# Order of the mLSTM convolution's ScalarE steps (first tap, SiLU, attention work) in the layer-0 slot loop

A Trainium2 kernel in raw Bass, reviewed for correctness before it was run.

## The reference

~~~python
import math
import jax
import jax.numpy as jnp
from jax import lax
import numpy as np
D_MODEL = 1024
BATCH = 1
SEQ = 512
DEPTH = 2
RMS_EPS = 1e-6
ROPE_THETA = 500000.0
HEAD_DIM = 64
ROPE_DIMS = HEAD_DIM // 4
Q_BLOCK = 128
NEG_INF = -1e30
MLSTM_HEADS = 4
MLSTM_HEAD_DIM = D_MODEL // 2 // MLSTM_HEADS
MLSTM_W = MLSTM_HEADS * MLSTM_HEAD_DIM
MLSTM_CHUNK = 64
CONV_WIDTH = 4
DIFF_HEADS = 4
DIFF_HEAD_DIM = D_MODEL // 2 // DIFF_HEADS // 2
DIFF_W = DIFF_HEADS * 2 * DIFF_HEAD_DIM
NSA_HEADS = D_MODEL // HEAD_DIM
NSA_KV_HEADS = 4
NSA_HEAD_DIM = HEAD_DIM
NSA_Q_W = NSA_HEADS * NSA_HEAD_DIM
NSA_KV_W = NSA_KV_HEADS * NSA_HEAD_DIM
CMP_BLOCK = 32
CMP_STRIDE = 16
CMP_HIDDEN = 256
SEL_BLOCK = 64
N_SEL = 6
N_LOCAL = 2
WINDOW = 256
NSA_Q_BLOCK = 32
FORCE_SCORE = 1e4
FFN_HIDDEN = -(-8 * D_MODEL // (3 * 256)) * 256
EVEN_SPLITS = (2 * MLSTM_W, MLSTM_W, MLSTM_W, MLSTM_HEADS, MLSTM_HEADS, DIFF_W, DIFF_W, DIFF_W)
ODD_SPLITS = (NSA_Q_W,) + (NSA_KV_W,) * 6 + (3 * NSA_HEADS,)
kernel_name = "hybrid_mlstm_diffattn_nsa_swiglu"
def rmsnorm(x, g):
    xf = x.astype(jnp.float32)
    y = xf * lax.rsqrt(jnp.mean(xf * xf, axis=-1, keepdims=True) + RMS_EPS)
    return (y * g.astype(jnp.float32)).astype(x.dtype)
def split_cols(t, sizes):
    return jnp.split(t, np.cumsum(sizes)[:-1].tolist(), axis=-1)
def partial_rope(x, pos):
    half = ROPE_DIMS // 2
    inv_freq = ROPE_THETA ** (-jnp.arange(half, dtype=jnp.float32) / half)
    ang = pos.astype(jnp.float32)[:, None] * inv_freq[None, :]
    cos = jnp.cos(ang)[:, None, :]
    sin = jnp.sin(ang)[:, None, :]
    xr = x[..., :ROPE_DIMS].astype(jnp.float32)
    x1, x2 = xr[..., :half], xr[..., half:]
    rot = jnp.concatenate([x1 * cos - x2 * sin, x2 * cos + x1 * sin], axis=-1)
    return jnp.concatenate([rot.astype(x.dtype), x[..., ROPE_DIMS:]], axis=-1)
def causal_depthwise_conv(x, w):
    c = x.shape[-1]
    return lax.conv_general_dilated(
        x, w[:, None, :].astype(x.dtype), window_strides=(1,),
        padding=[(CONV_WIDTH - 1, 0)], dimension_numbers=("NWC", "WIO", "NWC"),
        feature_group_count=c)
def mlstm_chunkwise(q, k, v, log_i, log_f):
    B, H, S, dk = q.shape
    dv = v.shape[-1]
    L = MLSTM_CHUNK
    nc = S // L
    f32 = jnp.float32
    chunk = lambda t: jnp.moveaxis(t.astype(f32).reshape(B, H, nc, L, *t.shape[3:]), 2, 0)
    qc = chunk(q)
    kc = chunk(k) * (dk ** -0.5)
    vc = chunk(v)
    ic = chunk(log_i)
    bc = jnp.cumsum(chunk(log_f), axis=-1)
    causal = jnp.tril(jnp.ones((L, L), dtype=bool))
    def step(carry, inp):
        C, n, m = carry
        qt, kt, vt, bt, it = inp
        logw = jnp.where(causal, bt[..., :, None] - bt[..., None, :] + it[..., None, :], -jnp.inf)
        inter = bt + m[..., None]
        m_t = jnp.maximum(inter, jnp.max(logw, axis=-1))
        w_intra = jnp.exp(logw - m_t[..., None])
        w_inter = jnp.exp(inter - m_t)
        s = jnp.einsum('bhtd,bhsd->bhts', qt, kt) * w_intra
        num = jnp.einsum('bhts,bhsv->bhtv', s, vt) + w_inter[..., None] * jnp.einsum('bhvd,bhtd->bhtv', C, qt)
        den = jnp.sum(s, axis=-1) + w_inter * jnp.einsum('bhd,bhtd->bht', n, qt)
        h = num / jnp.maximum(jnp.abs(den), jnp.exp(-m_t))[..., None]
        b_last = bt[..., -1]
        g = b_last[..., None] - bt + it
        m_new = jnp.maximum(b_last + m, jnp.max(g, axis=-1))
        wk = jnp.exp(g - m_new[..., None])
        decay = jnp.exp(b_last + m - m_new)
        C_new = decay[..., None, None] * C + jnp.einsum('bhs,bhsv,bhsd->bhvd', wk, vt, kt)
        n_new = decay[..., None] * n + jnp.einsum('bhs,bhsd->bhd', wk, kt)
        return (C_new, n_new, m_new), h
    init = (jnp.zeros((B, H, dv, dk), f32), jnp.zeros((B, H, dk), f32), jnp.zeros((B, H), f32))
    _, hs = lax.scan(step, init, (qc, kc, vc, bc, ic))
    return hs.transpose(1, 0, 3, 2, 4).reshape(B, S, H, dv)
def diff_attention(q, k, v, lam):
    B, S, H, _, dk = q.shape
    nq = S // Q_BLOCK
    qb = jnp.moveaxis(q.reshape(B, nq, Q_BLOCK, H, 2, dk), 1, 0)
    kpos = jnp.arange(S)
    scale = dk ** -0.5
    def block(args):
        qi, start = args
        s = jnp.einsum('bqhjd,bkhjd->bhjqk', qi, k).astype(jnp.float32) * scale
        qpos = start + jnp.arange(Q_BLOCK)
        s = jnp.where(kpos[None, :] <= qpos[:, None], s, -jnp.inf)
        p = jax.nn.softmax(s, axis=-1)
        a = p[:, :, 0] - lam * p[:, :, 1]
        return jnp.einsum('bhqk,bkhv->bqhv', a.astype(v.dtype), v)
    out = lax.map(block, (qb, jnp.arange(nq) * Q_BLOCK))
    return jnp.moveaxis(out, 0, 1).reshape(B, S, H, v.shape[-1])
def mlstm_diff_mixer(y, pos, layer_idx, w_in, conv_w, b_igate, b_fgate, mlstm_norm,
                     lam_q1, lam_k1, lam_q2, lam_k2, diff_norm, w_out):
    B, S, _ = y.shape
    qk_m, v_m, o_m, i_pre, f_pre, q_d, k_d, v_d = split_cols(y @ w_in, EVEN_SPLITS)
    qk_m = jax.nn.silu(causal_depthwise_conv(qk_m, conv_w))
    q_m, k_m = jnp.split(qk_m, 2, axis=-1)
    heads = lambda t: t.reshape(B, S, MLSTM_HEADS, MLSTM_HEAD_DIM).transpose(0, 2, 1, 3)
    log_i = (i_pre + b_igate).astype(jnp.float32).transpose(0, 2, 1)
    log_f = jax.nn.log_sigmoid((f_pre + b_fgate).astype(jnp.float32)).transpose(0, 2, 1)
    h_m = mlstm_chunkwise(heads(q_m), heads(k_m), heads(v_m), log_i, log_f)
    h_m = rmsnorm(h_m, mlstm_norm).astype(y.dtype) * jax.nn.sigmoid(o_m).reshape(B, S, MLSTM_HEADS, MLSTM_HEAD_DIM)
    qd = partial_rope(q_d.reshape(B, S, 2 * DIFF_HEADS, DIFF_HEAD_DIM), pos).reshape(B, S, DIFF_HEADS, 2, DIFF_HEAD_DIM)
    kd = partial_rope(k_d.reshape(B, S, 2 * DIFF_HEADS, DIFF_HEAD_DIM), pos).reshape(B, S, DIFF_HEADS, 2, DIFF_HEAD_DIM)
    vd = v_d.reshape(B, S, DIFF_HEADS, 2 * DIFF_HEAD_DIM)
    lam_init = 0.8 - 0.6 * math.exp(-0.3 * layer_idx)
    lam = (jnp.exp(jnp.sum(lam_q1.astype(jnp.float32) * lam_k1.astype(jnp.float32)))
           - jnp.exp(jnp.sum(lam_q2.astype(jnp.float32) * lam_k2.astype(jnp.float32))) + lam_init)
    o_d = diff_attention(qd, kd, vd, lam)
    o_d = rmsnorm(o_d, diff_norm) * (1.0 - lam_init)
    mixed = jnp.concatenate([h_m.reshape(B, S, MLSTM_W), o_d.reshape(B, S, DIFF_W)], axis=-1)
    return mixed @ w_out
def compress_blocks(kv, pos_emb, w1, w2):
    B, S, G, d = kv.shape
    r = CMP_BLOCK // CMP_STRIDE
    n_chunks = S // CMP_STRIDE
    n_cmp = n_chunks - r + 1
    ch = kv.reshape(B, n_chunks, CMP_STRIDE, G, d)
    blocks = jnp.concatenate([ch[:, j:j + n_cmp] for j in range(r)], axis=2)
    blocks = blocks + pos_emb[None, None, :, None, :]
    flat = blocks.transpose(0, 1, 3, 2, 4).reshape(B, n_cmp, G, CMP_BLOCK * d)
    return jax.nn.silu(flat @ w1) @ w2
def selection_cover(seq):
    r = CMP_BLOCK // CMP_STRIDE
    n_cmp = seq // CMP_STRIDE - r + 1
    n_blk = seq // SEL_BLOCK
    cs = np.arange(n_cmp) * CMP_STRIDE
    bs = np.arange(n_blk) * SEL_BLOCK
    inter = np.minimum(cs[:, None] + CMP_BLOCK, bs[None, :] + SEL_BLOCK) - np.maximum(cs[:, None], bs[None, :])
    return jnp.asarray(np.clip(inter, 0, None) / CMP_BLOCK, dtype=jnp.float32)
def nsa_mixer(y, pos, w_in, cmp_pos_k, cmp_w1_k, cmp_w2_k, cmp_pos_v, cmp_w1_v, cmp_w2_v, b_gate, w_out):
    B, S, _ = y.shape
    G, HPG, d = NSA_KV_HEADS, NSA_HEADS // NSA_KV_HEADS, NSA_HEAD_DIM
    scale = d ** -0.5
    q, k_c, v_c, k_s, v_s, k_w, v_w, gate_pre = split_cols(y @ w_in, ODD_SPLITS)
    kvh = lambda t: t.reshape(B, S, G, d)
    q = q.reshape(B, S, NSA_HEADS, d)
    q_rot = partial_rope(q, pos)
    kc = compress_blocks(kvh(k_c), cmp_pos_k, cmp_w1_k, cmp_w2_k)
    vc = compress_blocks(kvh(v_c), cmp_pos_v, cmp_w1_v, cmp_w2_v)
    n_cmp = kc.shape[1]
    cmp_end = jnp.arange(n_cmp) * CMP_STRIDE + (CMP_BLOCK - 1)
    n_blk = S // SEL_BLOCK
    n_sel = min(N_SEL, n_blk)
    cover = selection_cover(S)
    k_blocks = partial_rope(kvh(k_s), pos).reshape(B, n_blk, SEL_BLOCK, G, d).transpose(0, 3, 1, 2, 4)
    v_blocks = kvh(v_s).reshape(B, n_blk, SEL_BLOCK, G, d).transpose(0, 3, 1, 2, 4)
    pad = ((0, 0), (WINDOW, 0), (0, 0), (0, 0))
    kw_pad = jnp.pad(partial_rope(kvh(k_w), pos), pad)
    vw_pad = jnp.pad(kvh(v_w), pad)
    gates = jax.nn.sigmoid(gate_pre.reshape(B, S, NSA_HEADS, 3) + b_gate).reshape(B, S, G, HPG, 3)
    bi = jnp.arange(B)[:, None, None, None]
    gi = jnp.arange(G)[None, :, None, None]
    jb = jnp.arange(n_blk)
    nq = S // NSA_Q_BLOCK
    Qb = NSA_Q_BLOCK
    to_blocks = lambda t: jnp.moveaxis(t.reshape(B, nq, Qb, G, HPG, t.shape[-1]), 1, 0)
    def block(args):
        qp, qr, g, start = args
        qpos = start + jnp.arange(Qb)
        s_c = jnp.einsum('bqghd,bngd->bghqn', qp, kc).astype(jnp.float32) * scale
        vis_c = cmp_end[None, :] <= qpos[:, None]
        p_c = jax.nn.softmax(jnp.where(vis_c, s_c, NEG_INF), axis=-1) * vis_c
        o_c = jnp.einsum('bghqn,bngd->bqghd', p_c.astype(vc.dtype), vc)
        imp = jnp.einsum('bghqn,nj->bgqj', p_c, cover)
        rel = (qpos // SEL_BLOCK)[:, None] - jb[None, :]
        forced = (jb[None, :] == 0) | ((rel >= 0) & (rel < N_LOCAL))
        score = jnp.where(rel >= 0, jnp.where(forced, FORCE_SCORE, imp), -1.0)
        _, idx = lax.top_k(score, n_sel)
        k_g = k_blocks[bi, gi, idx].reshape(B, G, Qb, n_sel * SEL_BLOCK, d)
        v_g = v_blocks[bi, gi, idx].reshape(B, G, Qb, n_sel * SEL_BLOCK, d)
        kp = (idx[..., None] * SEL_BLOCK + jnp.arange(SEL_BLOCK)).reshape(B, G, Qb, n_sel * SEL_BLOCK)
        mask_s = (kp <= qpos[None, None, :, None])[:, :, None]
        s_s = jnp.einsum('bqghd,bgqmd->bghqm', qr, k_g).astype(jnp.float32) * scale
        p_s = jax.nn.softmax(jnp.where(mask_s, s_s, NEG_INF), axis=-1)
        o_s = jnp.einsum('bghqm,bgqmd->bqghd', p_s.astype(v_g.dtype), v_g)
        kwin = lax.dynamic_slice_in_dim(kw_pad, start, WINDOW + Qb, axis=1)
        vwin = lax.dynamic_slice_in_dim(vw_pad, start, WINDOW + Qb, axis=1)
        kp_w = start - WINDOW + jnp.arange(WINDOW + Qb)
        dist = qpos[:, None] - kp_w[None, :]
        mask_w = (dist >= 0) & (dist < WINDOW) & (kp_w[None, :] >= 0)
        s_w = jnp.einsum('bqghd,bkgd->bghqk', qr, kwin).astype(jnp.float32) * scale
        p_w = jax.nn.softmax(jnp.where(mask_w, s_w, NEG_INF), axis=-1)
        o_w = jnp.einsum('bghqk,bkgd->bqghd', p_w.astype(vwin.dtype), vwin)
        return g[..., 0:1] * o_c + g[..., 1:2] * o_s + g[..., 2:3] * o_w
    out = lax.map(block, (to_blocks(q), to_blocks(q_rot), to_blocks(gates), jnp.arange(nq) * Qb))
    return jnp.moveaxis(out, 0, 1).reshape(B, S, NSA_Q_W) @ w_out
def swiglu_ffn(h, norm_g, w_gate, w_up, w_down):
    y = rmsnorm(h, norm_g)
    return (jax.nn.silu(y @ w_gate) * (y @ w_up)) @ w_down
def setup_inputs(seed: int = 0) -> dict:
    key = jax.random.key(seed)
    keys = iter(jax.random.split(key, 64))
    nrm = lambda shape, s: jax.random.normal(next(keys), shape, jnp.float32) * s
    gain = lambda shape: 1.0 + nrm(shape, 0.02)
    D = D_MODEL
    p0 = sum(EVEN_SPLITS)
    p1 = sum(ODD_SPLITS)
    d = NSA_HEAD_DIM
    return {
        "x": nrm((BATCH, SEQ, D), 1.0),
        "l0_mix_norm": gain((D,)),
        "l0_w_in": nrm((D, p0), D ** -0.5),
        "l0_conv_w": nrm((CONV_WIDTH, 2 * MLSTM_W), CONV_WIDTH ** -0.5),
        "l0_b_igate": nrm((MLSTM_HEADS,), 0.1),
        "l0_b_fgate": 3.0 + nrm((MLSTM_HEADS,), 0.5),
        "l0_mlstm_norm": gain((MLSTM_HEADS, MLSTM_HEAD_DIM)),
        "l0_lam_q1": nrm((DIFF_HEAD_DIM,), 0.1),
        "l0_lam_k1": nrm((DIFF_HEAD_DIM,), 0.1),
        "l0_lam_q2": nrm((DIFF_HEAD_DIM,), 0.1),
        "l0_lam_k2": nrm((DIFF_HEAD_DIM,), 0.1),
        "l0_diff_norm": gain((DIFF_HEADS, 2 * DIFF_HEAD_DIM)),
        "l0_w_out": nrm((MLSTM_W + DIFF_W, D), (MLSTM_W + DIFF_W) ** -0.5),
        "l0_ffn_norm": gain((D,)),
        "l0_w_gate": nrm((D, FFN_HIDDEN), D ** -0.5),
        "l0_w_up": nrm((D, FFN_HIDDEN), D ** -0.5),
        "l0_w_down": nrm((FFN_HIDDEN, D), FFN_HIDDEN ** -0.5),
        "l1_mix_norm": gain((D,)),
        "l1_w_in": nrm((D, p1), D ** -0.5),
        "l1_cmp_pos_k": nrm((CMP_BLOCK, d), 0.02),
        "l1_cmp_w1_k": nrm((CMP_BLOCK * d, CMP_HIDDEN), (CMP_BLOCK * d) ** -0.5),
        "l1_cmp_w2_k": nrm((CMP_HIDDEN, d), CMP_HIDDEN ** -0.5),
        "l1_cmp_pos_v": nrm((CMP_BLOCK, d), 0.02),
        "l1_cmp_w1_v": nrm((CMP_BLOCK * d, CMP_HIDDEN), (CMP_BLOCK * d) ** -0.5),
        "l1_cmp_w2_v": nrm((CMP_HIDDEN, d), CMP_HIDDEN ** -0.5),
        "l1_b_gate": nrm((NSA_HEADS, 3), 0.1),
        "l1_w_out": nrm((NSA_Q_W, D), NSA_Q_W ** -0.5),
        "l1_ffn_norm": gain((D,)),
        "l1_w_gate": nrm((D, FFN_HIDDEN), D ** -0.5),
        "l1_w_up": nrm((D, FFN_HIDDEN), D ** -0.5),
        "l1_w_down": nrm((FFN_HIDDEN, D), FFN_HIDDEN ** -0.5),
        "final_norm": gain((D,)),
    }
def reference(x, l0_mix_norm, l0_w_in, l0_conv_w, l0_b_igate, l0_b_fgate, l0_mlstm_norm,
              l0_lam_q1, l0_lam_k1, l0_lam_q2, l0_lam_k2, l0_diff_norm, l0_w_out,
              l0_ffn_norm, l0_w_gate, l0_w_up, l0_w_down,
              l1_mix_norm, l1_w_in, l1_cmp_pos_k, l1_cmp_w1_k, l1_cmp_w2_k,
              l1_cmp_pos_v, l1_cmp_w1_v, l1_cmp_w2_v, l1_b_gate, l1_w_out,
              l1_ffn_norm, l1_w_gate, l1_w_up, l1_w_down, final_norm):
    pos = jnp.arange(x.shape[1], dtype=jnp.int32)
    mix_norms = (l0_mix_norm, l1_mix_norm)
    mix_params = (
        (l0_w_in, l0_conv_w, l0_b_igate, l0_b_fgate, l0_mlstm_norm,
         l0_lam_q1, l0_lam_k1, l0_lam_q2, l0_lam_k2, l0_diff_norm, l0_w_out),
        (l1_w_in, l1_cmp_pos_k, l1_cmp_w1_k, l1_cmp_w2_k,
         l1_cmp_pos_v, l1_cmp_w1_v, l1_cmp_w2_v, l1_b_gate, l1_w_out),
    )
    ffn_params = (
        (l0_ffn_norm, l0_w_gate, l0_w_up, l0_w_down),
        (l1_ffn_norm, l1_w_gate, l1_w_up, l1_w_down),
    )
    h = x
    for layer in range(DEPTH):
        y = rmsnorm(h, mix_norms[layer])
        if layer % 2 == 0:
            h = h + mlstm_diff_mixer(y, pos, layer, *mix_params[layer])
        else:
            h = h + nsa_mixer(y, pos, *mix_params[layer])
        h = h + swiglu_ffn(h, *ffn_params[layer])
    return rmsnorm(h, final_norm)
_drawn_inputs = setup_inputs
def setup_inputs(seed=0):
    import zlib
    import numpy as np
    out = dict(_drawn_inputs(seed))
    spreads = {}
    factors = {'l0_b_igate': 64.0,
     'l0_mlstm_norm': 7.226,
     'l0_lam_k1': 97.92,
     'l0_lam_q2': 6.933,
     'l0_lam_k2': 8.0,
     'l0_diff_norm': 4.838,
     'l0_ffn_norm': 3.962,
     'l1_mix_norm': 8.0,
     'l1_cmp_pos_k': 8.0,
     'l1_cmp_pos_v': 63.36,
     'l1_b_gate': 5.958,
     'l1_ffn_norm': 14.546,
     'final_norm': 24.435,
     'l0_lam_q1': 12.935}
    for name, (base, spread) in spreads.items():
        noise = np.random.default_rng([zlib.crc32(name.encode()), seed]).standard_normal(out[name].shape)
        drawn = base * np.exp(spread * noise) if base else spread * noise
        out[name] = jnp.asarray(drawn.astype(out[name].dtype))
    for name, factor in factors.items():
        out[name] = (out[name] * factor).astype(out[name].dtype)
    return out
~~~

## The kernel before

This version failed with a data race:

~~~text
RaceCondition: Single-core race (core 0)
READ(work2_65) without proper synchronization with prior op WRITE(work2_65) which is Activation instruction #139, but this READ is only synchronized with Activation instructions through #135.
Prior Instruction I-5712 : ACT Activation wait:S[bank_free1]>=9 out=[dt.float32@work2_65_set:[[516, 128], [1, 512]]] in=[dt.float32@work0_63_set+3:[[516, 128], [1, 512]], 0, dt.float32@feature_params_50_set+65:[[112, 128], [1, 1]], 0] func=ActivationFunctionType.Copy  update:S[conv_first]++1
Current Instruction I-5723 : ACT Activation wait:S[conv]>=3 out=[dt.float32@qk_m_89_set:[[4096, 128], [1, 512]]] in=[dt.float32@work2_65_set:[[516, 128], [1, 512]], 0, 1, 0] func=ActivationFunctionType.Silu  update:S[qk_done]++1
~~~

Parts that the change does not touch are left out, as marked.

~~~python
from contextlib import ExitStack
import concourse.bass as bass
from concourse import mybir
ALU = mybir.AluOpType
ACT = mybir.ActivationFunctionType
AX = mybir.AxisListType
F32 = mybir.dt.float32
F32R = mybir.dt.float32r
P = 128
D = 1024
T = 512
KT = D // P
TT = T // P
FFN = 2816
HT = FFN // P
HALF = HT // 2
EPS = 1e-6
BIG = 1e30
GROUPS, HEADS, HD = 4, 16, 64
NSEL = 6
NCMP, CPAD = 31, 32
CHUNKS = 16
CCOLS = GROUPS * NCMP
LAM_INIT = 0.2
UNIT = HALF * P
VMW = 4 * (P + 1)
MIXED = 9
RAW, SPL = 4, 2
ABANKS = 4
C_CONV, C_MLN, C_DFN, C_POSK, C_POSV, PROWS = 40, 72, 76, 80, 96, 112
GAIN = [0, 8, 16, 24, 32]
K_IDENT, K_ONES, K_ROPEC, K_ROPES, K_CAUSAL, K_WIN = 0, 128, 256, 768, 1280, 1792
K_CADD, K_VIS, K_TRI, K_SEL, K_KLT, K_SA, K_SB, K_HALF, K_END = 2176, 2304, 2336, 2464, 2976, 3040, 3048, 3056, 3088
# ... lines 34 to 76 left out
UNIT_LIST = (L0_UNITS + run("WO0", 8) + run("UP0", 2 * HT) + run("DN0", 16) + L1_UNITS
             + run("WO1", 8) + run("UP1", 2 * HT) + run("DN1", 16))
UNITS = len(UNIT_LIST)
AT = {unit: u for u, unit in enumerate(UNIT_LIST)}
FIRST = {name: AT[name, 0] for name, _ in UNIT_LIST}
WIDTH = {"IF": KT * 8, "GT": KT * 48, "DN0": UNIT, "DN1": UNIT}
# ... lines 83 to 88 left out
TILES = ([("X", b) for b in range(8)] + [("PAR", 0)]
# ... lines 90 to 97 left out
SLOTS = 20
SLOT0 = AT["QD", 0]
DECAY_AT = (9, 17, 21, 25)
# ... lines 101 to 122 left out
BANK = plan_banks()
SWAP = [i + 8 if i < 8 else i - 8 if i < 16 else i for i in range(32)]
SET_ORDER = [(3, 1), (2, 1), (2, 0), (3, 0), (1, 1), (1, 0), (0, 1), (0, 0)]
NSETS = TT * 2 * HEADS
DUP_AT = [("KS", 1), ("KW", 0), ("KW", 1), ("Q", 0)]
CMP_FIRST = {("VC", 1): 0, ("KS", 0): 1, ("KS", 1): 4, ("KW", 0): 7, ("KW", 1): 10, ("Q", 0): 13, ("Q", 1): 16,
# ... lines 129 to 149 left out
def trunk(nc, A, consts, out):
    with ExitStack() as ctx:
# ... lines 152 to 158 left out
        def S(name):
            if name not in sems:
                sems[name] = ctx.enter_context(nc.semaphore(name))
# ... lines 162 to 241 left out
        abank = [ctx.enter_context(nc.psum_tensor(f"acc{b}", [P, T], F32)) for b in range(ABANKS)]
        aux = ctx.enter_context(nc.psum_tensor("aux", [P, 4, T], F32))
# ... lines 244 to 246 left out
        FIN = [[abank[2], abank[3]], [aux[:, 2, :], aux[:, 3, :]], [abank[1], aux[:, 1, :]], [abank[2], abank[3]]]
        TR = abank[2][:, 0:P]
        OUT = [abank[3][:, :], aux[:, 2, :]]
# ... lines 250 to 831 left out
        def _(act):
# ... lines 833 to 887 left out
                    if name == "VM":
                        act.wait_ge(S("negM_rows"), 4)
                        act.activation(nmb[:, tcol(3)], aux[:, 0, :], ACT.Copy).then_inc(S("negM_taken"), 1)
                elif name == "IF":
                    act.wait_ge(S("f_pre"), 1)
                    act.activation(grow[0:4, 0:T], fpre, ACT.Abs).then_inc(S("f_soft"), 1)
                    act.wait_ge(S("f_soft"), 1)
                    act.activation(grow[0:4, 0:T], grow[0:4, 0:T], ACT.Exp, scale=-1.0).then_inc(S("f_soft"), 1)
                    act.wait_ge(S("f_soft"), 2)
                    act.activation(grow[0:4, 0:T], grow[0:4, 0:T], ACT.Ln, bias=1.0).then_inc(S("f_soft"), 1)
                elif name == "VM" and j == 1:
                    act.wait_ge(S("lam_sums"), 2)
                    act.activation(lame, lams, ACT.Exp).then_inc(S("lam_exps"), 1)
                elif name == "VM" and j == 2:
                    act.wait_ge(S("u_col"), 1)
                    act.activation(em2col, aux[:, 0, 16:32], ACT.Exp, scale=2.0).then_inc(S("exp_negm"), 1)
                    for h in range(3):
                        act.wait_ge(S("negM_rows"), h + 1)
                        act.activation(nmb[:, tcol(h)], aux[:, 1 + h, :], ACT.Copy).then_inc(S("negM_taken"), 1)
                elif name in ("WO0", "WO1"):
                    n = 1 + 2 * int(name[2])
                    if name == "WO0":
                        wait_taken(act, (name, j))
                        norm_y(n, j)
                        if j == 7:
                            split_high(act, u + SPL)
                        square(n, j)
                        return
                    if j == 7:
                        wait_unit(act, u)
                        for m in range(3):
                            norm_y(n, m)
                        split_high(act, u + SPL)
                    wait_taken(act, (name, j))
                    square(n, j)
                    if j == 7:
                        for m in range(3, KT):
                            norm_y(n, m)
                elif name == "KC" and j == 0:
                    norm_rows(2)
                elif name in ("Q", "KS", "KW", "VC"):
                    if (name, j) == ("Q", 3):
                        act.wait_ge(S("hidden_turned"), 1)
                        act.activation(hid.rearrange("p (k g n) -> p k g n", k=2, n=CPAD)[:, :, :, 0:NCMP],
                                       aux[:, 3, 0:256].rearrange("p (k m) -> p k m", m=P)[:, :, 0:CCOLS]
                                       .rearrange("p k (g n) -> p k g n", n=NCMP), ACT.Copy).then_inc(S("hidden_in"), 1)
                    if (name, j) == ("Q", 4):
                        act.wait_ge(S("kc_product"), 1)
                        act.activation(kcd, ps(("KCD", 0))[:, 0:P], ACT.Copy).then_inc(bank_free(("KCD", 0)), 1)
                    for e in cmp_entries((name, j)):
                        cmp_high(e)
                    if (name, j) in DUP_AT:
                        duplicate_keys(DUP_AT.index((name, j)))
                elif name in ("C1K", "C1V") and j == 3:
                    wait_unit(act, u)
                    act.activation(hrow[0:CCOLS, col(name == "C1V", 256)], aux[0:CCOLS, 2, 0:256], ACT.Silu)\
                       .then_inc(S("hidden_taken"), 1)
                    if name == "C1V":
                        cmp_exp(0)
                elif name == "VSW":
                    if j == 0:
                        act.wait_ge(S("hidden_turned"), 2)
                        act.wait_ge(S("v_hidden_zero"), 2)
                        for hc in range(2):
                            turned = aux[:, 3, hc * P:hc * P + CCOLS].rearrange("p (g n) -> p g n", n=NCMP)
                            act.activation(vhid[hc].rearrange("p (g h n) -> p g h n", h=4, n=CPAD)[:, :, :, 0:NCMP],
                                           turned.unsqueeze(2).to_broadcast([P, GROUPS, 4, NCMP]), ACT.Copy)\
                               .then_inc(S("hidden_in"), 1)
                    if j == 1:
                        act.wait_ge(S("gates_added"), 1)
                        act.activation(gates, gates, ACT.Sigmoid).then_inc(S("gates"), 1)
                    if j == 3:
                        wait_unit(act, u)
                        for i in (0, 2):
                            taken_scaled(vsw[:, tcol(i)], (name, i), i)
                    if j >= 1:
                        cmp_take(j - 1)
                    if j < 3:
                        cmp_exp(j + 1)
            def duplicate_keys(k):
                r = 8 + k
                act.wait_ge(S("rope_done"), 3 * r + 3)
                dst = ksd if k < 2 else kwd
                for g in range(2):
                    for half in range(2):
                        o = act.activation(dst[64 * half:64 * half + 64, tcol(2 * (k % 2) + g)],
                                           tmp[r % 2][64 * g:64 * g + 64, 0:T], ACT.Copy)
                o.then_inc(S("dup_done"), 1)
            def cmp_exp(i):
                act.wait_ge(S("c_shifted"), i + 1)
                act.activation(tmp[i % 2][:, 0:T], tmp[i % 2][:, 0:T], ACT.Exp, scale=HD ** -0.5)\
                   .then_inc(S("c_exp"), 1)
            def cmp_take(i):
                act.wait_ge(S("c_turned"), i + 1)
                act.activation(cT[i], aux[:, 2, :], ACT.Copy).then_inc(S("c_probsT"), 1)
            def cmp_high(e):
                v, c = e // CHUNKS, e % CHUNKS
                if c == 0:
                    wait_taken(act, (("KC", "VC")[v], 0))
                    wait_taken(act, (("KC", "VC")[v], 1))
                if v and c % 4 == 0:
                    wait_unit(act, AT["C1K", c // 4])
                act.activation(kph[:, c * CCOLS:(c + 1) * CCOLS].rearrange("p (g n) -> p g n", n=NCMP),
                               cmp_view(v, c), ACT.Identity,
                               bias=par[:, C_POSK + e:C_POSK + e + 1]).then_inc(S("cmp_high"), 1)
            def ffn_post(layer, t, c, it=0):
                n, per = HT * layer + t, 2
                if c == 0:
                    wait_taken(act, (f"UP{layer}", 2 * t), it, 1)
                    act.activation(tmp[2 * (t % 2)][:, 0:T], tmp[2 * (t % 2)][:, 0:T], ACT.Silu)\
                       .then_inc(S("silu"), 1)
                else:
                    act.wait_ge(S("ffn_prod"), n + 1 + it * per)
                    act.wait_ge(S("par_ready"), 1)
                    act.activation(Gh[:, tile_at(t, it, 2)], tmp[2 * (t % 2) + 1][:, 0:T], ACT.Copy)\
                       .then_inc(S("ffn_high"), 1)
            def down_post(layer, m, it=0):
                n = 2 + 2 * layer
                wait_taken(act, (f"DN{layer}", m), it, 1)
                act.wait_ge(S("par_ready"), 1)
                if n < 4:
                    norm_y(n, m, it)
                else:
                    act.activation(hg[:, tile_at(m, it)], hT[:, tile_at(m, it)], ACT.Copy,
                                   scale=par[:, gain_at(n, m, it)]).then_inc(S("gained"), 1)
                square(n, m, it)
            def ffn(layer):
                u0, n = FIRST[f"UP{layer}"], 1 + 2 * layer
                for c in range(4):
                    split_high(act, u0 + SPL + c)
                    if c == 0:
                        norm_rows(n)
                    ffn_post(layer, c // 2, c % 2)
                with act.Fori(0, HT // 2 - 2) as it:
                    for c in range(4):
                        split_high(act, u0 + SPL + 4 + c, it, 4)
                        ffn_post(layer, 2 + c // 2, c % 2, it)
                for c in range(4):
                    split_high(act, u0 + SPL + 2 * HT - 4 + c)
                    ffn_post(layer, HT - 2 + c // 2, c % 2)
                for c in range(16):
                    split_high(act, FIRST[f"DN{layer}"] + SPL + c)
                    if c % 2 and (layer, c) != (1, 15):
                        down_post(layer, c // 2)
            for u in range(SPL, SLOT0):
                split_high(act, u + SPL)
                post(u)
            def exponentials(n):
                m, h, i = step(n)
                w = (i + 1) * P
                for j in range(2):
                    s, c = 2 * (n % 4) + j, 2 * (n % 8) + j
                    act.wait_ge(S("d_max"), 2 * n + j + 1)
                    act.activation(sn[s][:, 0:w], sn[s][:, 0:w], ACT.Exp, scale=-1.0, bias=nmx[:, c:c + 1],
                                   accum_out=rsum[:, c:c + 1]).then_inc(S("d_exp"), 1)
            def decay_exp(h):
                act.wait_ge(S("m_log"), h + 1)
                d = decay[h % 2][:, 0:block_at(4)]
                act.activation(d, d, ACT.Exp).then_inc(S("m_exp"), 1)
            def take_probs_T(n):
                w = (n % 4 + 1) * P
                act.wait_ge(S("d_turned"), n + 1)
                if n >= 2:
                    act.wait_ge(S("o_sum"), n - 1)
                act.activation(pT[n % 2][:, 0:w], aux[:, 3, 0:w], ACT.Copy).then_inc(S("d_probsT"), 1)
            def head_square(n):
                act.wait_ge(S("o_sum"), n + 1)
                if n:
                    act.wait_ge(S("o_sq"), n)
                act.activation(osq, OUT[n % 2][:, 0:P], ACT.Square, scale=(P * EPS) ** -0.5,
                               accum_out=hss[:, n:n + 1]).then_inc(S("o_sq"), 1)
            def head_scaled(n):
                act.wait_ge(S("o_rms"), n + 1)
                if n >= 2:
                    act.wait_ge(S("o_turned"), n - 1)
                act.activation(osb[n % 2], OUT[n % 2][:, 0:P], ACT.Copy, scale=hrc[:, n:n + 1])\
                   .then_inc(S("o_scaled"), 1)
            def work(b):
                if 2 <= b < 18:
                    take_probs_T(b - 2)
                if 3 <= b < 35:
                    head_square(b - 3)
                if 4 <= b < 36:
                    head_scaled(b - 4)
                if b < 16:
                    exponentials(b)
                if b - 3 in DECAY_AT:
                    decay_exp(DECAY_AT.index(b - 3))
            def head_high(k, cols=slice(0, T)):
                h = k % 4
                act.activation(mixh[k // 4][:, h * T + cols.start:h * T + cols.stop], num(k)[:, cols], ACT.Copy)\
                   .then_inc(S("mix_high"), 1)
            def silu(q):
                m = q // 2 + 4 * (q % 2)
                act.wait_ge(S("conv"), 3 * (q + 1))
                act.activation(qk[:, tcol(m)], tmp[2 + q % 2][:, 0:T], ACT.Silu).then_inc(S("qk_done"), 1)
            for s in range(SLOTS):
                u = SLOT0 + s
                name, j = UNIT_LIST[u]
                split_high(act, u + SPL)
                if name == "QK":
                    q = s - 8
                    wait_taken(act, (name, j))
                    act.activation(tmp[2 + q % 2][:, 0:T], tmp[q % 2][:, 3:3 + T], ACT.Copy,
                                   scale=par[:, C_CONV + 24 + j:C_CONV + 25 + j]).then_inc(S("conv_first"), 1)
                if s >= 2:
                    work(2 * s - 4)
                if s == 10:
                    silu(0)
                if 10 <= s <= 16:
                    silu(s - 9)
                if name == "O":
                    wait_taken(act, (name, j))
                    act.activation(so[:, tcol(j)], so[:, tcol(j)], ACT.Sigmoid).then_inc(S("sig_o"), 1)
                if s in (6, 8, 10, 12):
                    h = (s - 6) // 2
                    act.wait_ge(S("o_num"), 4 * h + 4)
                    head_high(4 + h)
                if s >= 17:
                    act.wait_ge(S("head_gated"), s - 16)
                    head_high(s - 17)
                if s >= 2:
                    work(2 * s - 3)
            act.wait_ge(S("o_num"), 31)
            head_high(3, slice(0, 3 * P))
            act.wait_ge(S("o_num"), 32)
            head_high(3, slice(3 * P, T))
            for u in range(FIRST["WO0"], FIRST["UP0"]):
                if u < FIRST["UP0"] - 1:
                    split_high(act, u + SPL)
                post(u)
            ffn(0)
            for u in range(FIRST["KC"], FIRST["WO1"]):
                split_high(act, u + SPL)
                post(u)
            cmp_take(3)
            for n in range(0, NSETS + 4, 2):
                for m in (n, n + 1):
                    if m >= NSETS:
                        break
                    i, win, h = set_of(m)
                    w = set_tiles(i, win) * P
                    act.wait_ge(S("s_max"), m + 1)
                    if m >= 16 and m % 8 == 0:
                        act.wait_ge(S("s_coef"), m // 8 - 1)
                    act.activation(sr[m % 4][:, 0:w], sr[m % 4][:, 0:w], ACT.Exp, scale=-1.0,
                                   bias=nmx[:, m % 16:m % 16 + 1], accum_out=rsum[:, m % 16:m % 16 + 1])\
                       .then_inc(S("s_exp"), 1)
                for m in (n - 4, n - 3):
                    if m >= 0 and on_act(m):
                        if m == 0:
                            act.wait_ge(S("c_sum"), 2 * TT)
                        take_probs(act, m)
            for q in range(8):
                i, half = TT - 1 - q // 2, q % 2
                act.wait_ge(S("rows_turned"), q + 1)
                act.activation(yh.rearrange("p (m t) -> p m t", t=T)[:, 4 * half:4 * half + 4, col(i)],
                               aux[:, 2 + q % 2, :].rearrange("p (m t) -> p m t", t=P), ACT.Copy)\
                   .then_inc(S("mix_high"), 1)
            for u in range(FIRST["WO1"], FIRST["UP1"]):
                if u < FIRST["UP1"] - 1:
                    split_high(act, u + SPL)
                post(u)
            ffn(1)
            for h in range(2):
                tokens = slice(7 * T + 256 * h, 7 * T + 256 * h + 256)
                act.wait_ge(S("half_added"), h + 1)
                if h == 0:
                    act.wait_ge(S("sq_sum"), 27 + 7)
                act.activation(tmp[2][:, 256 * h:256 * h + 256], hT[:, tokens], ACT.Square)\
                   .then_inc(S("half_square"), 1)
                act.activation(hg[:, tokens], hT[:, tokens], ACT.Copy, scale=par[:, gain_at(4, 7)])\
                   .then_inc(S("half_gained"), 1)
                act.wait_ge(S("out_scale"), h + 1)
                for i in (2 * h, 2 * h + 1):
                    act.wait_ge(S("fin_high"), i + 1)
                    act.activation(orow[:, i * D + T:i * D + 2 * T], FIN[i][1][:, :], ACT.Copy,
                                   scale=rcol[:, i:i + 1]).then_inc(S("out_high"), 1)
        @block.vector
        def _(dve):
            def norm_low(n, m, it=0, step=1):
                dve.wait_ge(S("y_high"), 8 * n + m + 1 + it * 2)
                dve.scalar_tensor_tensor(out=yl[:, tile_at(m, it, 2)], in0=hT[:, tile_at(m, it, 2)],
                                         scalar=par[:, gain_at(n, m, it)],
                                         in1=yh[:, tile_at(m, it, 2)].bitcast(F32),
                                         op0=ALU.mult, op1=ALU.subtract).then_inc(S("y_low"), 1)
            def mean_square(n):
                if n == 0:
                    dve.wait_ge(S("x_sq"), TT)
                    src = ssx
                else:
                    dve.wait_ge(S("norm_cols"), n)
                    src = aux[:, 0, 0:8].rearrange("p (i w) -> p i w", w=2)[:, :, 0]
                dve.tensor_scalar(msq, src, 1.0 / D, EPS, ALU.mult, ALU.add).then_inc(S("msq"), 1)
            def norm_diag(n):
                dve.wait_ge(S("rcol"), n + 1)
                dve.tensor_tensor(tmp[3][:, 0:T].rearrange("p (i t) -> p i t", t=P),
                                  ident.unsqueeze(1).to_broadcast([P, TT, P]),
                                  rcol.unsqueeze(2).to_broadcast([P, TT, P]), ALU.mult).then_inc(S("norm_diag"), 1)
            def take(dst, tile, it=0, per=0, lo=0, hi=P, cols=slice(0, T)):
                return dve.tensor_tensor(dst, ps(tile)[lo:hi, cols], rinv[lo:hi, cols], ALU.mult)
            dve.wait_ge(S("ident_in"), 16)
            dve.memset(hid, 0.0).then_inc(S("pads"), 1)
            for b in range(0, 8, 2):
                i = b // 2
                dve.wait_ge(S("x_turned"), b + 1)
                dve.tensor_copy(hT.rearrange("p (m t) -> p m t", t=T)[:, 0:4, col(i)],
                                ps(("X", b))[:, :].rearrange("p (m t) -> p m t", t=P)).then_inc(bank_free(("X", b)), 1)
            dve.wait_ge(S("par_turned"), 1)
            dve.tensor_copy(par, ps(("PAR", 0))[:, 0:PROWS]).then_inc(bank_free(("PAR", 0)), 1)
            wait_taken(dve, ("PAR", 0))
            dve.tensor_scalar(par[:, C_MLN:C_DFN], par[:, C_MLN:C_DFN], EPS ** -0.5, None, ALU.mult)
            dve.tensor_scalar(par[:, C_DFN:C_POSK], par[:, C_DFN:C_POSK], (1.0 - LAM_INIT) * EPS ** -0.5, None,
                              ALU.mult).then_inc(S("par_ready"), 1)
            for m in range(2):
                norm_low(0, m)
            split_low(dve, 0)
            for m in range(2, 4):
                norm_low(0, m)
            split_low(dve, 1)
            for m in range(4, KT):
                norm_low(0, m)
            split_low(dve, 2)
            split_low(dve, 3)
            mean_square(0)
            norm_diag(0)
            dve.wait_ge(S("consts_in"), 16)
            dve.wait_ge(S("rinv"), 1)
            def lam_sums():
                for k in range(2):
                    a = lamv[:, 128 * k:128 * k + 64]
                    dve.tensor_tensor_reduce(a, a, lamv[:, 128 * k + 64:128 * k + 128], 1.0, 0.0, ALU.mult, ALU.add,
                                             lams[:, k:k + 1]).then_inc(S("lam_sums"), 1)
            def lam_full():
                dve.wait_ge(S("lam_exps"), 1)
                dve.tensor_scalar(neglam[:, 0:1], lame[:, 1:2], lame[:, 0:1], -LAM_INIT, ALU.subtract, ALU.add)\
                   .then_inc(S("neglam"), 1)
            def rope_swap(r, src):
                dve.stream_shuffle(tmp[2 + r % 2][:, 0:T], src, SWAP).then_inc(S("swapped"), 1)
            def post(u):
                name, j = stage_of(u)
                if name == "VM" and j == 0:
                    gate_rows()
                    lam_sums()
                elif name == "IF":
                    wait_unit(dve, u)
                    dve.wait_ge(S("small_in"), 13 * 16)
                    take(ipre, ("IF", 0), hi=4)
                    dve.tensor_tensor(fpre, ps(("IF", 0))[32:36, :], rinv[32:36, :], ALU.mult)\
                       .then_inc(bank_free(("IF", 0)), 1)
                    wait_taken(dve, ("IF", 0))
                    dve.tensor_scalar(fpre, fpre, bif[0:4, 1:2], None, ALU.add).then_inc(S("f_pre"), 1)
                elif name == "VM" and j == 2:
                    dve.wait_ge(S("gate_cols"), 1)
                    dve.tensor_copy(ucol, aux[:, 0, 0:16]).then_inc(S("u_col"), 1)
                    lam_full()
                elif name in ("VM", "VD") and j == 3:
                    wait_unit(dve, u)
                    for i in (1, 3):
                        dve.tensor_scalar(v_dst(name, i), ps((name, i))[:, :].rearrange("p (h n) -> p h n", n=P),
                                          rcol[:, i:i + 1], None, ALU.mult).then_inc(bank_free((name, i)), 1)
                elif name == "VSW":
                    if j == 0:
                        dve.wait_ge(S("gates_turned"), 1)
                        dve.tensor_tensor(gates.rearrange("p (i n) -> p i n", n=48),
                                          aux[:, 2, 0:192].rearrange("p (i n) -> p i n", n=48),
                                          bgate.unsqueeze(1).to_broadcast([P, TT, 48]), ALU.add)\
                           .then_inc(S("gates_added"), 1)
                        dve.wait_ge(S("rope_done"), 60)
                    if j == 3:
                        token_take(u, vsw)
                    else:
                        cmp_shift(j + 1)
                    cmp_probs(j)
                    if j == 1:
                        dve.wait_ge(S("vc_product"), 1)
                        dve.wait_ge(S("vc_zero"), 1)
                        for h in range(4):
                            a = slice(32 * h, 32 * h + 32)
                            o = dve.tensor_copy(vcb[a, :].rearrange("p (g n) -> p g n", n=256)[:, :, col(h, HD)],
                                                aux[a, 3, 0:256].rearrange("p (g n) -> p g n", n=HD))
                        o.then_inc(S("vcb"), 1)
                elif name in ("KS", "KW"):
                    wait_unit(dve, u)
                    r = {"KS": 8, "KW": 10}[name] + j
                    dve.wait_ge(S("rope_done"), 3 * (r - 1))
                    if r >= 10:
                        dve.wait_ge(S("dup_done"), r - 9)
                    take(tmp[r % 2][:, 0:T], (name, j)).then_inc(bank_free((name, j)), 1)
                    wait_taken(dve, (name, j))
                    rope_swap(r, tmp[r % 2][:, 0:T])
                    for e in cmp_entries((name, j)):
                        cmp_low(e)
                elif name == "Q":
                    wait_unit(dve, u)
                    r = 12 + j
                    take(qraw[:, tcol(j)], ("Q", j)).then_inc(bank_free(("Q", j)), 1)
                    wait_taken(dve, ("Q", j))
                    dve.wait_ge(S("rope_done"), 3 * (r - 1))
                    rope_swap(r, qraw[:, tcol(j)])
                    for e in cmp_entries((name, j)):
                        cmp_low(e)
                    if j == 2:
                        for hc in range(2):
                            dve.memset(vhid[hc], 0.0).then_inc(S("v_hidden_zero"), 1)
                elif name in ("KC", "VC"):
                    wait_unit(dve, u)
                    if name == "KC" and j == 0:
                        mean_square(2)
# ... lines 1297 to 1716 left out
        def _(pool):
# ... lines 1718 to 1753 left out
            def ffn(layer):
                rms(1 + 2 * layer)
                def product(t, it=0):
                    pool.wait_ge(S("silu"), HT * layer + t + 1 + it * 2)
                    wait_taken(pool, (f"UP{layer}", 2 * t + 1), it, 1)
                    up = tmp[2 * (t % 2) + 1][:, 0:T]
# ... lines 1760 to 1843 left out
_INS = ['x', 'l0_mix_norm', 'l0_w_in', 'l0_conv_w', 'l0_b_igate', 'l0_b_fgate', 'l0_mlstm_norm', 'l0_lam_q1',
# ... lines 1845 to 1848 left out
def kernel(**inputs):
# ... lines 1850 to 1855 left out
    for name in _INS:
        a = _np.ascontiguousarray(inputs[name])
        arrays[f"in_{name}_dram"] = a
        aps[name] = nc.dram_tensor(f"in_{name}_dram", a.shape, _mybir.dt.from_np(a.dtype), kind="ExternalInput").ap()
    arrays["shape_consts_dram"] = shape_constants()
    consts = nc.dram_tensor("shape_consts_dram", (P, K_END), _mybir.dt.float32, kind="ExternalInput").ap()
    out = nc.dram_tensor("out_0_dram", (1, T, D), _mybir.dt.float32, kind="ExternalOutput").ap()
# ... lines 1863 to 1866 left out
~~~

## The change

The layer-0 slot loop overlaps differential attention with the mLSTM q/k projection. For each of the eight QK tiles, ScalarE writes the first convolution tap into one of two work buffers, another engine adds three taps, and ScalarE applies SiLU into `qk`. The change moves the SiLU of tile 0 to the top of slot 10, before tile 2's first tap takes over the same buffer. The other SiLUs keep their place, one slot after their tile's first tap.

~~~diff
--- before.py
+++ after.py
@@ -1084,17 +1084,17 @@
             for s in range(SLOTS):
                 u = SLOT0 + s
                 name, j = UNIT_LIST[u]
                 split_high(act, u + SPL)
+                if s == 10:
+                    silu(0)
                 if name == "QK":
                     q = s - 8
                     wait_taken(act, (name, j))
                     act.activation(tmp[2 + q % 2][:, 0:T], tmp[q % 2][:, 3:3 + T], ACT.Copy,
                                    scale=par[:, C_CONV + 24 + j:C_CONV + 25 + j]).then_inc(S("conv_first"), 1)
                 if s >= 2:
                     work(2 * s - 4)
-                if s == 10:
-                    silu(0)
                 if 10 <= s <= 16:
                     silu(s - 9)
                 if name == "O":
                     wait_taken(act, (name, j))
~~~

## The check

The check is the build for the chip, then a run in the instruction-level simulator with its race detector on. The run must end, and the outputs must be finite and agree with the reference within bounds. The ways it can end:

A. it passes
B. a data race: two accesses to the same memory (SBUF, PSUM or DRAM) that nothing orders, a PSUM bank conflict among them
C. a semaphore race: a wait that different increments can meet, or an increment or clear that is not ordered with a wait and can change what the wait sees
D. deadlock or hang: instructions wait on each other for ever, whether the build finds the cycle, the simulator stops, or the run times out
E. NaN or inf turns up in an output or on the way
F. wrong values: finite, but they differ from the reference by more than the check allows
G. a read of memory that was never written or still holds another tile's data, or an access out of bounds
H. the build refuses the kernel: no space, an operand or instruction that the hardware rules do not allow, or a check of the builder such as low-precision accumulation
I. the chip stops the program with an error

## The review, before the run

**The fault being repaired.** Tile q uses `tmp[2 + q % 2]` as its accumulator, so tiles 0 and 2 share `tmp[2]`. QK tiles occupy slots 8 to 15 (`q = s - 8`). In the old order, slot 10 issued the first tap of q=2 into `tmp[2]` and only then `silu(0)`, which reads `tmp[2]`. That was the reported race, and it also meant wrong data. Now `silu(0)` comes first.

**Every trip, new order.**
- s=8: tap(0) writes `tmp[2]`. s=9: tap(1) writes `tmp[3]`.
- s=10: silu(0) reads `tmp[2]`, tap(2) writes `tmp[2]`, silu(1) reads `tmp[3]`.
- s=11: tap(3) writes `tmp[3]`, silu(2) reads `tmp[2]`.
- s=12 to 15: tap(s-8), then silu(s-9), which is always the other parity.
- s=16: silu(7) reads `tmp[3]`.

Each silu(q) now precedes tap(q+2), and no SiLU is skipped or repeated.

**RAW on the accumulator.** `act.wait_ge(S("conv"), 3 * (q + 1))` waits for all three later taps of tile q. Those taps must follow `conv_first` q+1, so the wait also covers ScalarE's own first tap. For q=0 the threshold is 3 and for q=1 it is 6; each lies beyond the tap that wrote the buffer.

**WAR on the accumulator.** silu(0) and tap(2) run on ScalarE with no semaphore between them. The Trainium skill's PSUM page calls the ScalarE queue strict FIFO. Its VectorE page warns about same-engine read-after-write, which is a different hazard from a write behind an earlier read. The same silu(q), tap(q+2) pattern holds for q=1 to 5 and is not new. Some risk remains that the detector wants an explicit `qk_done` wait here.

**Deadlock from the earlier wait.** Tap(2) already stood near the top of slot 10 behind `wait_taken(act, (name, j))`, that is, behind the take into `tmp[0]`. That take overwrites what the tile 0 taps read, so it must follow them. The old run got past tap(2) and reached the SiLU with no race reported on `tmp[0]`, which supports that order. ScalarE therefore needed the tile 0 taps finished at this point anyway, and `conv >= 3` adds no new condition.

silu(1) still waits for 6 ahead of `work(17)`. Its position is unchanged, but the failing run never reached it. The tap code is not shown, so this cannot be closed completely.

**Destination `qk`.** silu(0) writes column tile m=0 and silu(1) writes m=4. silu(0) no longer follows the waits inside `work(16)` (`d_turned` 15, `o_sum` 14, `o_rms` 13). If `qk` shares storage with attention operands, that could matter. However, `work(15)` at the end of slot 9 runs `exponentials(15)`, which waits for `d_max >= 32`, so every score matmul has already finished. If the storage were shared with `sn`, tile 0 would correspond to step 12, whose `d_turned >= 13` wait is in `work(14)`. Both possibilities are closed for silu(0).

**Counts.** `qk_done` still rises eight times in the order 0 to 7, `conv_first` eight times and `conv` 24 times. Consumers see the same thresholds. Every remaining `work(b)` keeps its order relative to the others.

**Checked and safe.**
- `work(16)` reads PSUM and attention buffers and does not touch `tmp[2]`.
- `split_high` stays ahead of everything in the slot.
- `tmp[q % 2][:, 3:3 + T]` fits the 516-wide tile.
- The first tap's gain column is unchanged.
- SiLU shapes and dtypes are unchanged, and no PSUM bank is affected.

**Least trust.** The part of the slot loop after silu(0) was never executed by the failing version: silu(1) to silu(7) against the hidden tap code, and the reuse of `qk`. The unsynchronised WAR on `tmp[2]` and `tmp[3]` is next.

Chances: A 0.70, B 0.14, C 0.01, D 0.07, E 0.01, F 0.04, G 0.01, H 0.01, I 0.01.

Forecast: A.

## The result

The version failed with a data race.

~~~text
RaceCondition: Single-core race (core 0)
WRITE(work2_65) without proper synchronization with prior op READ(work2_65) which is Activation instruction #139, but this WRITE is only synchronized with Activation instructions through #134.
Prior Instruction I-5712 : ACT Activation wait:S[conv]>=3 out=[dt.float32@qk_m_89_set:[[4096, 128], [1, 512]]] in=[dt.float32@work2_65_set:[[516, 128], [1, 512]], 0, 1, 0] func=ActivationFunctionType.Silu  update:S[qk_done]++1
Current Instruction I-5714 : ACT Activation wait:S[bank_free1]>=9 out=[dt.float32@work2_65_set:[[516, 128], [1, 512]]] in=[dt.float32@work0_63_set+3:[[516, 128], [1, 512]], 0, dt.float32@feature_params_50_set+65:[[112, 128], [1, 1]], 0] func=ActivationFunctionType.Copy  update:S[conv_first]++1
~~~

## The repair

A later version passed the same check. Against the failing version:

~~~diff
--- before.py
+++ after.py
@@ -1084,18 +1084,20 @@
             for s in range(SLOTS):
                 u = SLOT0 + s
                 name, j = UNIT_LIST[u]
                 split_high(act, u + SPL)
                 if s == 10:
                     silu(0)
                 if name == "QK":
                     q = s - 8
                     wait_taken(act, (name, j))
+                    if q >= 2:
+                        act.wait_ge(S("qk_done"), q - 1)
                     act.activation(tmp[2 + q % 2][:, 0:T], tmp[q % 2][:, 3:3 + T], ACT.Copy,
                                    scale=par[:, C_CONV + 24 + j:C_CONV + 25 + j]).then_inc(S("conv_first"), 1)
                 if s >= 2:
                     work(2 * s - 4)
                 if 10 <= s <= 16:
                     silu(s - 9)
                 if name == "O":
                     wait_taken(act, (name, j))
                     act.activation(so[:, tcol(j)], so[:, tcol(j)], ACT.Sigmoid).then_inc(S("sig_o"), 1)
~~~

## Why

**The fault.** QK tiles 0 and 2 share one accumulator, because `tmp[2 + q % 2]` is `tmp[2]` for both. After the change, ScalarE reads it and then overwrites it. Nothing that the race detector counts orders the two.

**The trip.** The prior instruction waits for `S[conv]>=3`. Since `silu(q)` waits for `3 * (q + 1)`, this is `silu(0)`, issued at s=10. The current instruction reads `work0_63_set+3` and takes its scale from `feature_params_50_set+65`. `C_CONV + 24 + j` is 64 + j, so j is 1. `qk` column tile 1 belongs to q=2 under `m = q // 2 + 4 * (q % 2)`, and s=10 gives `q = s - 8` = 2. It is therefore the first tap of tile 2 in the same trip.

**Order of events.** The steps of ScalarE's code at s=10 that matter here come after `split_high`:

1. `silu(0)` waits for `conv` at 3, reads `tmp[2]` and raises `qk_done` to 1.
2. The tap waits in `wait_taken(act, (name, j))`, which is `S[bank_free1]>=9` in the message. It then writes `tmp[2]`.

The bank wait says that tile 2's projection has been taken from PSUM. The history behind that signal reaches ScalarE's own instructions only through #134. `silu(0)` is #139. Its completion is signalled by `qk_done`, and the tap does not wait for that. The detector gives no credit for two compute instructions standing in order in ScalarE's queue, so it reports the write as unordered with the read.

The change did mend the first fault. In the old order the tap of tile 2 came before `silu(0)`, so the SiLU would have read tile 2's tap. Moving the call replaced a wrong order with the right order, but left that order unsignalled.

**The repair.** It adds `if q >= 2:` and `act.wait_ge(S("qk_done"), q - 1)` before the tap; nothing else changes. `qk_done` rises once per SiLU, in the order 0 to 7, so the value q - 1 means that `silu(q - 2)` has completed. That is the last reader of the accumulator the tap is about to overwrite.

- q=2 waits for 1, which is `silu(0)` at the top of s=10.
- q=3 waits for 2, which is `silu(1)` in s=10; the tap is in s=11.
- q=7 waits for 6, which is `silu(5)` in s=14; the tap is in s=15.

For q=0 and q=1 no earlier QK tile has used the buffer, so there is no earlier SiLU to wait for, hence the guard. The wait names the true last reader, so it orders the two accesses and does not merely quiet the check. The version with it passed.

The earlier move of `silu(0)` is needed as well. In the older order the tap of tile 2 comes first in ScalarE's queue and `silu(0)` comes behind it. The new wait there would have held the queue for an increment queued behind it, a deadlock by the code (not run).

**Not settled.** The run stopped at the first race. Whether the taps of tiles 3 to 7 would each have been reported is not run. The taker's code behind `bank_free1` is among the lines left out.

## On a chip

Harm on a chip is not shown. The two instructions sit in order on one engine; the Trainium skill's page "ScalarE: Activation LUTs" says back-to-back ACTIVATEs overlap by about 93 ns, so queue order is not completion, but nothing shown says that a later write can overtake an earlier instruction's reads. The detector's objection is certain; damage to data is open.

## The review in hindsight

The review found the exact pair and then discounted it: "silu(0) and tap(2) run on ScalarE with no semaphore between them." It relied on queue order and on calling the known hazard "a different hazard from a write behind an earlier read", though it did add that "Some risk remains that the detector wants an explicit `qk_done` wait here." Queue order is an argument about the chip, while the check includes a race detector.

The detector's rule was already on view. The earlier message names two Activation instructions, #139 and one later in the same queue, and still says the read "is only synchronized with Activation instructions through #135". So program order on one engine earned nothing there. That pair was a read behind a write, but reading the message for its rule, and not only for its pair, would have pointed strongly to this outcome.

The code pointed the same way. ScalarE waits on its own semaphores elsewhere, as in `act.wait_ge(S("o_sq"), n)` before `osq` is written again.

The remark that the pattern for q=1 to 5 "is not new" carried no weight. The earlier run stopped at `silu(0)`, before any of those pairs was reached, so none had been accepted. The review gave B 0.14 and ranked this hazard behind the later trips. Its order of the SiLUs and its counts were right.

## What to carry to other kernels

When two instructions are swapped to mend a race, check the new order for its own signal: a read before a write turns a read-after-write into a write-after-read on the same buffer. In both messages this race detector gave no credit for program order between two instructions of one engine, so check that a buffer reused on one engine has a semaphore path from its last reader to the next write, or an explicit drain between them. Read an earlier race message for the rule it reveals as well as for the pair it names. Where the awaited increment comes from the waiting engine itself, check also that it stands earlier in that engine's queue.
